# A change to a kernel

A Trainium2 kernel in raw Bass. Each change is traced through the code before it is run; then its result is given, and at the end why.

## The inputs

From the reference program:

~~~python
D_MODEL = 1024
BATCH = 1
SEQ = 1024
DEPTH = 2
DEC_BATCH = 8
DEC_SEQ = 1
PAST_LEN = 4096
PAGE_SIZE = 128
MIX_W = D_MODEL
MLA_V = 128
MLA_W = D_MODEL // 2
MLA_HEADS = MLA_W // MLA_V
MLA_NOPE = 128
MLA_ROPE = 64
MLA_QK = MLA_NOPE + MLA_ROPE
Q_LORA = (3 * D_MODEL) // 8
KV_LORA = D_MODEL // 4
ROPE_THETA = 10000.0
ATTN_SCALE = MLA_QK ** -0.5
Q_BLOCK = 128
RWKV_W = D_MODEL // 4
RWKV_HEAD = 64
RWKV_HEADS = RWKV_W // RWKV_HEAD
DECAY_LORA = 64
ICLR_LORA = 64
SHIFT_W = 3 * RWKV_W + DECAY_LORA + ICLR_LORA
GN_EPS = 64e-5
GM_W = D_MODEL // 4
GM_GROUPS = 4
GM_GROUP_W = GM_W // GM_GROUPS
CHUNK = 128
IN_SPLITS = (Q_LORA, KV_LORA, MLA_ROPE, MLA_W, SHIFT_W, RWKV_W, GM_W, GM_W, GM_W)
IN_W = Q_LORA + KV_LORA + MLA_ROPE + MLA_W + SHIFT_W + RWKV_W + 3 * GM_W
RMS_EPS = 1e-6
kernel_name = "hybrid_mla_rwkv7_gmlp_step"
F32 = jnp.float32
~~~

The reference program's inputs, by name, type and shape:

~~~text
x_prompt: float32 [1, 1024, 1024]
x_sample: float32 [8, 1, 1024]
c_prompt: float32 [1, 1024]
c_sample: float32 [8, 1024]
cache_ckv: float32 [2, 320, 128, 256]
cache_kpe: float32 [2, 320, 128, 64]
page_table: int32 [8, 32]
state_wkv: float32 [2, 8, 4, 64, 64]
state_shift: float32 [2, 8, 896]
w_ada: float32 [2, 1024, 3072]
b_ada: float32 [2, 3072]
norm_pre_g: float32 [2, 1024]
norm_post_g: float32 [2, 1024]
w_in: float32 [2, 1024, 3136]
q_norm_g: float32 [2, 384]
kv_norm_g: float32 [2, 256]
w_uq: float32 [2, 384, 4, 192]
w_uk: float32 [2, 256, 4, 128]
w_uv: float32 [2, 256, 4, 128]
rw_mu: float32 [2, 896]
rw_w0: float32 [2, 256]
rw_w_decay_up: float32 [2, 64, 256]
rw_a0: float32 [2, 256]
rw_w_a_up: float32 [2, 64, 256]
rw_k_k: float32 [2, 256]
rw_k_a: float32 [2, 256]
rw_r_k: float32 [2, 4, 64]
rw_lnx_g: float32 [2, 256]
rw_lnx_b: float32 [2, 256]
gm_ln_g: float32 [2, 256]
gm_ln_b: float32 [2, 256]
gm_w_s: float32 [2, 4, 128, 128]
gm_b_s: float32 [2, 4, 128]
w_out: float32 [2, 1024, 1024]
~~~

## The kernel

This version passes the check below. Parts that the changes do not touch are left out, as marked.

~~~python
import itertools
from contextlib import ExitStack
import numpy as np
import concourse.bass as bass
from concourse import mybir
F32 = mybir.dt.float32
I32 = mybir.dt.int32
ALU = mybir.AluOpType
ACT = mybir.ActivationFunctionType
AX = mybir.AxisListType
P = 128
D = 1024
KT = D // P
S = 1024
NS = 8
T = S + NS
NT = S // P
DEPTH = 2
H = 4
# ... lines 20 to 78 left out
def bass_hybrid_trunk(nc, a):
    with ExitStack() as ctx:
# ... lines 81 to 87 left out
        PB = ctx.enter_context(nc.psum_tensor("PB", [P, 8, 512], F32))
        R0 = sb("R0", [P, 8 * T])
        R1 = sb("R1", [P, 4 * 1032])
        R2 = sb("R2", [P, 10 * T])
        R3 = sb("R3", [P, 15416])
        R4 = sb("R4", [P, 7 * (T + 1)])
        WUQ = sb("WUQ", [P, 2304])
# ... lines 95 to 121 left out
        mixT = R0[:].rearrange("p (k t) -> p k t", t=T)
        hT = R2[:, 0:8 * T].rearrange("p (k t) -> p k t", t=T)
        xt = R3[:, 0:9 * D].rearrange("p (t d) -> p t d", d=D)
        ring = R1[:, 0:4096].rearrange("p (s k c) -> p s k c", s=4, c=P)
        pT = R4[:].rearrange("p (j t) -> p j t", t=T + 1)
# ... lines 127 to 133 stand in the diff
        wukT = R3[:, 10288:10288 + 1024].rearrange("p (h r) -> p h r", r=KVL)
        kpeT = R3[:, 14384:14384 + T]
        ckvT = R2[:, 8 * T:10 * T].rearrange("p (k t) -> p k t", t=T)
# ... lines 137 to 142 left out
        wuq = WUQ[:].rearrange("p (k c) -> p k c", c=768)
        vraw = WUQ[:].rearrange("p (t c) -> p t c", c=256)
# ... lines 145 to 167 left out
        with nc.Fori(0, DEPTH) as layer:
# ... lines 169 to 189 left out
            ms = small[:, 9:18]
            rx = small[:, 18:27]
            mhalf = small[:, 27:60]
            cP = WUQ[:, 0:256].rearrange("p (k m) -> p k m", m=32)
            am = WUQ[:, 256:1280].rearrange("p (r c) -> p r c", r=2)
            with nc.Block() as block:
# ... lines 196 to 206 left out
                def _(pe):
                    pe.wait_ge(cp_ready, 1)
                    def products(k):
                        pe.wait_ge(ada_in[k % NADA], 16 * (k // NADA + 1))
                        for n in range(6):
                            o = 32 * (n % 4)
                            mm = pe.matmul(PB[o:o + 32, 6 * (n // 4), :], cP[:, k, :], ada[k % NADA][:, n * 512:(n + 1) * 512],
                                           start=(k == 0), stop=(k == KT - 1), skip_group_check=True)
# ... lines 215 to 238 left out
                def _(pool):
                    pool.wait_ge(ms_ready, 1)
                    pool.tensor_tensor(rx, ms, mhalf[:, 0:9], ALU.pow).then_inc(rx_ready, 1)
                @block.vector
                def _(dve):
# ... lines 244 to 247 left out
                    dve.tensor_scalar(ms, ss, 1.0 / D, 1e-6, ALU.mult, ALU.add).then_inc(ms_ready, 1)
# ... lines 249 to 277 left out
                def _(act):
                    act.wait_ge(s_init, 48)
                    for t in range(9):
                        n = P if t < NT else NS
                        sq = act.activation(R2[0:n, t * D:(t + 1) * D], xt[0:n, t, :], ACT.Square, accum_out=ss[0:n, t:t + 1])
# ... lines 283 to 302 left out
            sm_free = sem("sm_free")
# ... lines 304 to 325 left out
            zt = R1[:, 0:512].rearrange("p (s f t) -> p s f t", s=2, f=2)
            big = [f"q{i}" for i in range(3)] + [f"qn{i}" for i in range(4)] + [f"k{i}" for i in range(4)] \
# ... lines 328 to 334 stand in the diff
            smlno = {n: i for i, n in enumerate(sml)}
            blkno = {n: i for i, (n, _, _) in enumerate(BLOCKS)}
            rows = lambda t: P if t < NT else NS
            cols = lambda t: slice(t * P, t * P + rows(t))
            bigbank = lambda n: PB[:, 3 * (bigno[n] % 2):3 * (bigno[n] % 2) + 3, 0:CH]
            smlbank = lambda *n: PB[:, 6 + smlno[n] % 2, :]
            with nc.Block() as block:
# ... lines 342 to 384 left out
                def _(pe):
# ... lines 386 to 388 left out
                    def free_small(*n):
                        if smlno[n] >= 2:
                            pe.wait_ge(sm_free, smlno[n] - 1)
# ... lines 392 to 403 left out
                    for t in range(9):
                        free_small("kv", t)
                        for k in range(KT):
                            mm = pe.matmul(smlbank("kv", t)[0:rows(t), 0:KVW], hT[:, k, cols(t)], wkv_in[:, k, :],
# ... lines 408 to 411 left out
                    for t in range(8):
                        for k in range(3):
                            pe.matmul(smlbank("ssq", 0)[:, t:t + 1], mixT[:, k, cols(t)], ones[:, 0:1], start=(k == 0), stop=(k == 2))
                    for k in range(3):
                        mm = pe.matmul(smlbank("ssq", 0)[:, 8:16], ones, mixT[:, k, S:T], start=(k == 0), stop=(k == 2))
# ... lines 417 to 425 left out
                    def q_rotary(t):
                        free_small("qp", t)
                        for k in range(3):
                            mm = pe.matmul(smlbank("qp", t)[0:rows(t), 0:256], qd[:, k, cols(t)], wuq[:, k, 512:768],
                                           start=(k == 0), stop=(k == 2))
                        mm.then_inc(sm_full, 1)
                    def q_turn(t):
                        free_small("qt", t)
                        pe.wait_ge(qr_done, t + 1)
                        for f in range(2):
                            mm = pe.transpose(smlbank("qt", t)[:, f * P:f * P + rows(t)], qtmp[0:rows(t), t % 2, 0, f * P:(f + 1) * P],
                                              ident[0:rows(t), 0:rows(t)])
                        mm.then_inc(sm_full, 1)
                    q_rotary(0)
                    for t in range(1, 9):
                        q_rotary(t)
# ... lines 442 to 448 stand in the diff
                        pe.wait_ge(ckv_fin, t + 1)
                        for j in range(2):
                            pe.transpose(smlbank("kt", t)[:, j * P:j * P + rows(t)], kvraw[0:rows(t), t, j * P:(j + 1) * P],
                                         ident[0:rows(t), 0:rows(t)])
                        pe.transpose(smlbank("kt", t)[:, 2 * P:2 * P + rows(t)], kpeo[0:rows(t), t, :],
                                     ident[0:rows(t), 0:rows(t)]).then_inc(sm_full, 1)
                    pe.wait_ge(s_w, 16 * 13)
                    pe.wait_ge(sm_free, smlno[("kt", 8)] + 1)
# ... lines 457 to 465 left out
                    for r in range(2):
                        for h in range(H):
                            mm = pe.matmul(smlbank("qabs", 0)[:, r * 32 + h * 8:r * 32 + h * 8 + 8], wukT[:, h, r * P:(r + 1) * P],
                                           qT[:, h, S:T], start=True, stop=True)
                    mm.then_inc(sm_full, 1)
                    free_small("qps", 0)
                    for h in range(H):
                        mm = pe.transpose(smlbank("qps", 0)[:, h * 8:h * 8 + 8], qdup[:, h].rearrange("p w c -> p (w c)"), ident[0:NS, 0:NS])
                    mm.then_inc(sm_full, 1)
                    for t in range(8):
                        free_small("v", t)
                        for k in range(2):
                            mm = pe.matmul(smlbank("v", t), ckvT[:, k, cols(t)], wuv[:, k, :], start=(k == 0), stop=(k == 1))
# ... lines 479 to 484 left out
                    for t in range(9):
                        free_small("gv", t)
                        for k in range(KT):
                            for j, i in enumerate((i0, i1)):
                                mm = pe.matmul(smlbank("gv", t)[0:rows(t), j * P:(j + 1) * P], hT[:, k, cols(t)], ring[:, i % 4, k, :],
                                               start=(k == 0 and j == 0), stop=(k == KT - 1), skip_group_check=True)
# ... lines 491 to 495 left out
                    for t in range(8):
                        free_small("z", t)
                        for g in range(4):
                            r = (g % 2) * 64
                            mm = pe.matmul(smlbank("z", t)[r:r + 64, (g // 2) * P:(g // 2 + 1) * P], vraw[:, t, g * 64:(g + 1) * 64],
                                           wsT[:, g, :], start=(g < 2), stop=True, skip_group_check=True)
                        mm.then_inc(sm_full, 1)
                    free_small("zs", 0)
                    for f in range(2):
                        mm = pe.transpose(smlbank("zs", 0)[:, f * NS:(f + 1) * NS], vraw[0:NS, 8, f * P:(f + 1) * P], ident[0:NS, 0:NS])
                    mm.then_inc(sm_full, 1)
                @block.scalar
                def _(act):
                    def full(n):
                        act.wait_ge(big_full, bigno[n] + 1)
                    for f in range(3):
                        full(f"q{f}")
                        act.activation(mixT[:, f, :].rearrange("p (c t) -> p c t", c=3), bigbank(f"q{f}"), ACT.Square)
                        act.activation(qd[:, f, :].rearrange("p (c t) -> p c t", c=3), bigbank(f"q{f}"), ACT.Identity,
                                       scale=vec[:, V_QN + f:V_QN + f + 1]).then_inc(big_free, 1)
                    for t in range(9):
# ... lines 517 to 519 left out
                        sq = act.activation(R2[:, 8 * T + (t % 8) * KVL:8 * T + (t % 8 + 1) * KVL], kvraw[:, t, 0:KVL], ACT.Square, accum_out=sskv[:, t:t + 1])
                    sq.then_inc(sskv_done, 1)
                    for h in range(H):
                        full(f"qn{h}")
                        act.activation(qT[:, h, :].rearrange("p (c t) -> p c t", c=3), bigbank(f"qn{h}"), ACT.Identity).then_inc(big_free, 1)
                    for h in range(H):
                        full(f"k{h}")
                        b = 3 * (bigno[f"k{h}"] % 2)
                        act.activation(kT[:, h, :].rearrange("p (c t) -> p c t", c=2), PB[:, b:b + 2, :], ACT.Identity).then_inc(big_free, 1)
                    for n, to in [(f"g{i}", mixT[:, i, :]) for i in range(4)] + [(f"gg{i}", mixT[:, 6 + i, :]) for i in range(2)]:
                        full(n)
                        act.activation(to.rearrange("p (c t) -> p c t", c=3), bigbank(n), ACT.Silu).then_inc(big_free, 1)
# ... lines 532 to 539 left out
                    for f in range(2):
                        full(f"rg{f}")
                        act.activation(mixT[:, 4 + f, :].rearrange("p (c t) -> p c t", c=3), bigbank(f"rg{f}"), ACT.Silu).then_inc(big_free, 1)
                @block.gpsimd
                def _(pool):
# ... lines 545 to 558 left out
                    for f in range(2):
                        pool.wait_ge(big_free, bigno[f"gu{f}"] + 1)
                        pool.tensor_tensor(mixT[:, 6 + f, :], mixT[:, 6 + f, :], uT[:, f, :], ALU.mult).then_inc(u_done, 1)
# ... lines 562 to 568 left out
                def _(dve):
# ... lines 570 to 580 left out
                    for t in range(9):
                        full("kv", t)
                        dve.tensor_copy(kvraw[0:rows(t), t, :], smlbank("kv", t)[0:rows(t), 0:KVW]).then_inc(sm_free, 1)
                        dve.drain().then_inc(kv_done, 1)
                    full("ssq", 0)
                    dve.tensor_scalar(msq, smlbank("ssq", 0)[:, 0:16], 1.0 / QL, 1e-6, ALU.mult, ALU.add).then_inc(sm_free, 1)
# ... lines 587 to 594 left out
                    def rotate(t):
                        full("qp", t)
                        n = rows(t)
                        if t >= 2:
                            dve.wait_ge(sm_full, smlno[("qt", t - 2)] + 1)
                        x = smlbank("qp", t)[0:n, 0:256].rearrange("p (h w c) -> p h w c", h=H, w=2)
# ... lines 601 to 606 left out
                        dve.tensor_tensor(B[:, :, 1], x[:, :, 0], r[:, 64:96].unsqueeze(1).broadcast_to([n, H, 32]), ALU.mult).then_inc(sm_free, 1)
# ... lines 608 to 612 left out
                                dve.tensor_copy(qdup[:, :, w], qtmp[0:n, 0, 0].rearrange("p (h c) -> p h c", h=H))
                            dve.drain()
# ... lines 615 to 626 stand in the diff
                        dve.tensor_copy(ckvT[:, :, cols(t)], k3[:, 0:2, 0:rows(t)])
                        if t == 8:
                            dve.tensor_copy(knt[:], k3[:, :, 0:NS])
                        dve.tensor_copy(kpeT[:, cols(t)], k3[:, 2, 0:rows(t)]).then_inc(sm_free, 1)
                    dve.wait_ge(big_free, bigno["qn3"] + 1)
                    dve.tensor_tensor(qT[:, :, S:T], qT[:, :, S:T], rqs.unsqueeze(1).broadcast_to([P, H, NS]), ALU.mult).then_inc(qs_done, 1)
                    full("qabs", 0)
                    dve.tensor_copy(qabs[:].rearrange("p r (b h) -> p r h b", h=H),
                                    smlbank("qabs", 0)[:, 0:64].rearrange("p (r h b) -> p r h b", r=2, h=H)).then_inc(sm_free, 1)
                    full("qps", 0)
                    dve.tensor_tensor(qps[:].rearrange("p b h -> p h b"), smlbank("qps", 0)[:, 0:32].rearrange("p (h b) -> p h b", h=H),
                                      rqs.unsqueeze(1).broadcast_to([P, H, NS]), ALU.mult).then_inc(sm_free, 1)
                    for t in range(8):
                        full("v", t)
                        dve.tensor_copy(vv[:, t, :], smlbank("v", t)).then_inc(sm_free, 1)
                    for t in range(9):
                        full("gv", t)
                        dve.tensor_copy(vraw[0:rows(t), t, :], smlbank("gv", t)[0:rows(t), 0:256]).then_inc(sm_free, 1)
# ... lines 645 to 655 left out
                    for t in range(8):
                        full("z", t)
                        dve.tensor_tensor(zt[:, t % 2], smlbank("z", t)[:, 0:256].rearrange("p (f c) -> p f c", f=2), bsB[:], ALU.add).then_inc(sm_free, 1)
                        dve.drain()
                        dve.tensor_tensor(mixT[:, 6:8, cols(t)], mixT[:, 6:8, cols(t)], zt[:, t % 2], ALU.mult)
                    full("zs", 0)
                    for f in range(2):
                        dve.tensor_scalar(zt[:, 0, f, 0:NS], smlbank("zs", 0)[:, f * NS:(f + 1) * NS], vec[:, V_W00 + f:V_W00 + f + 1],
                                          vec[:, V_B0 + f:V_B0 + f + 1], ALU.mult, ALU.add)
                    dve.drain()
                    dve.tensor_tensor(mixT[:, 6:8, S:T], mixT[:, 6:8, S:T], zt[:, 0, :, 0:NS], ALU.mult)
            s_sh = sem("s_sh")
            sc_full = sem("sc_full")
            nb_ready = sem("nb_ready")
            ex_done = sem("ex_done")
            pr_ready = sem("pr_ready")
            pt_full = sem("pt_full")
            pt_done = sem("pt_done")
            pv_full = sem("pv_full")
            pv_done = sem("pv_done")
# ... lines 676 to 683 left out
            b_done = sem("b_done")
            rk_done = sem("rk_done")
# ... lines 686 to 693 stand in the diff
            mxr, nbr = small[:, 139:171], small[:, 171:203]
# ... lines 695 to 708 stand in the diff
                + [("bo", f, c) for f in range(2) for c in range(3)]
            uno = {u: i for i, u in enumerate(UN)}
# ... lines 711 to 714 left out
            with nc.Block() as block:
                @block.sync
                def _(sp):
                    sp.dma_start(dram("shift"), pT[:, :, S:T + 1]).then_inc(s_sh, 16)
# ... lines 719 to 739 stand in the diff
                        pe.wait_ge(pr_ready, n + 1)
                        for j in range(i + 1):
# ... lines 742 to 755 stand in the diff
                            pe.wait_ge(rd_done, u)
                        if w == "bo":
# ... lines 758 to 764 left out
                        else:
                            if u == 6:
                                pe.wait_ge(ra_done, 2)
# ... lines 768 to 799 stand in the diff
                            act.activation(X[:, f, 0:S], X[:, f, 0:S], ACT.Exp, scale=-KAPPA).then_inc(ea_done, 1)
                            return
                        act.wait_ge(rd_done, 24)
                        act.wait_ge(cm_done, f + 1)
                        act.activation(X[:, 2 + f, 0:S], X[:, f, 0:S], ACT.Exp, scale=KAPPA).then_inc(ea_done, 1)
                        act.activation(decs[:, f, :], X[:, f, S:T], ACT.Exp, scale=-KAPPA)
# ... lines 806 to 818 stand in the diff
                            act.wait_ge(mx_done, 7)
                            act.activation(q_(6)[0:64, :], q_(6)[0:64, :], ACT.Tanh).then_inc(ra_done, 1)
# ... lines 821 to 848 left out
                        pool.tensor_tensor(A2[:, f, 0:S], A2[:, f, 0:S], X[:, 2 + f, 0:S], ALU.mult)
                    pool.drain()
# ... lines 851 to 858 stand in the diff
                        dve.drain()
                        dve.tensor_reduce(mxr[:, n:n + 1], src, AX.X, ALU.max)
# ... lines 861 to 876 stand in the diff
                        dve.scalar_tensor_tensor(q_(j), X[:, j % 4, :], vec[:, V_MU + j:V_MU + j + 1], q_(j), ALU.mult, ALU.add).then_inc(mx_done, 1)
                    def key_gain(f):
# ... lines 879 to 896 left out
                    def unit(w, f, c):
# ... lines 898 to 900 left out
                        else:
                            to = {"ss": A3, "w": X, "a": A2}[w]
                            dve.tensor_copy(to[:, f, chunk(c)], PB[:, 7, 0:CH]).then_inc(rd_done, 1)
# ... lines 904 to 912 left out
                    def log_decay(f):
# ... lines 914 to 919 left out
                        dve.drain()
                        dve.tensor_tensor(cend[:, f, :].unsqueeze(2), x[:, :, HC - 1:HC], cmid[:, f, :].unsqueeze(2), ALU.subtract)
# ... lines 922 to 937 stand in the diff
                            key_gain(n - 7)
                        if N_SS + 3 <= n < N_SS + 9:
# ... lines 940 to 942 left out
                        if n in (N_Z + 8, N_Z + 9):
# ... lines 944 to 956 stand in the diff
            pg_in = [sem(f"pg_in{i}") for i in range(QS)]
# ... lines 958 to 1006 left out
            Bm = R2[:, o4:o4 + 640].rearrange("p (n d c) -> p n d c", n=LEVELS, d=4)
            Tm, Tc, XX, Lo = (R2[:, o4 + o:o4 + o + P].rearrange("p (d c) -> p d c", d=4) for o in (640, 768, 896, 1024))
            Zs, Sg = (R2[:, o4 + o:o4 + o + P].rearrange("p (f v) -> p f v", f=2) for o in (1152, 1280))
            PT = R2[:, o4 + 1408:o4 + 1920].rearrange("p (s m) -> p s m", s=4)
            ssv, stm = (R2[:, o4 + o:o4 + o + 1024].rearrange("p (v k) -> p v k", k=64) for o in (1920, 2944))
            svrow = R2[0:NS, o4 + 1920:o4 + 1920 + 1536]
# ... lines 1013 to 1020 left out
            KTr = WUQ[:, 0:2048].rearrange("p (n j c) -> p n j c", n=4, j=16)
            osb = WUQ[:, 0:256]
            nU = WUQ[:, 2048:2304].rearrange("p (c f v) -> p c f v", c=2, f=2)
# ... lines 1024 to 1029 left out
            qslot = lambda q: R3[:, (q % QS) * QW:(q % QS + 1) * QW].rearrange("p (s c) -> p s c", c=KW)
# ... lines 1031 to 1051 left out
            with nc.Block() as block:
# ... lines 1053 to 1072 left out
                def _(pe):
# ... lines 1074 to 1080 left out
                    for q in range(4):
                        for c in range(4):
                            pe.matmul(PB[32 * c:32 * c + 32, 4, q * 64:(q + 1) * 64], ident[:, 32 * q:32 * q + 32], qa,
                                      start=True, stop=True, skip_group_check=True)
                    for w in range(2):
                        pe.matmul(PB[0:32, 4, 320:328], qabs[:, w, :], knt[:, w, :], start=(w == 0), stop=False, skip_group_check=True)
                    pe.matmul(PB[0:32, 4, 320:328], qk, knt[0:64, 2, :], start=False, stop=True, skip_group_check=True)
                    for w in range(2):
                        for c in range(4):
                            mm = pe.matmul(PB[32 * c:32 * c + 32, 4, 256 + 32 * w:288 + 32 * w], ident[0:64, 32 * w:32 * w + 32], qk,
                                           start=True, stop=True, skip_group_check=True)
                    mm.then_inc(q4_full, 1)
                    hp = (slice(0, 64), slice(64, 128))
                    qp = [slice(32 * q, 32 * q + 32) for q in range(4)]
                    heads = [(d, d // 2, d % 2, w) for d in range(4) for w in range(2)]
                    def prepare(p, n):
# ... lines 1097 to 1099 left out
                        at = lambda c, lo=0, w=HC: slice(p * P + c * HC + lo, p * P + c * HC + lo + w)
                        at1 = lambda c: slice(p * P + c * HC + 1, p * P + c * HC + HC + 1)
                        if n == "MA":
                            if p >= 1:
                                pe.wait_ge(ty_done, p)
                            for d, c, f, _ in heads[::2]:
                                for w in range(2):
                                    pe.matmul(B[64 * w:64 * w + 32, 0, d, :], A2[hp[w], f, at(c, 0, 32)], A1[hp[w], f, at(c)],
                                              start=True, stop=True, skip_group_check=True)
                                    pe.matmul(B[64 * w + 32:64 * w + 64, 0, d, 0:32], A2[hp[w], f, at(c, 32, 32)], A1[hp[w], f, at(c, 32, 32)],
                                              start=True, stop=True, skip_group_check=True)
                            for d, c, f, w in heads:
                                mm = pe.matmul(B[hp[w], 1, d, :], A2[hp[w], f, at(c)], pT[hp[w], f, at1(c)],
                                               start=True, stop=True, skip_group_check=True)
                            mm.then_inc(ma_full, 1)
                        elif n == "AK":
                            if p >= 1:
                                pe.wait_ge(oo_done, p)
                            for d, c, f, w in heads:
                                pe.matmul(B6[hp[w], d, 0, :], pT[hp[w], 2 + f, at1(c)], A1[hp[w], f, at(c)],
                                          start=True, stop=True, skip_group_check=True)
                            for d, c, f, w in heads:
                                mm = pe.matmul(B6[hp[w], d, 1, :], pT[hp[w], 2 + f, at1(c)], pT[hp[w], f, at1(c)],
                                               start=True, stop=True, skip_group_check=True)
                            mm.then_inc(ak_full, 1)
                        elif n == "TA":
                            pe.wait_ge(ak_done, p + 1)
                            T6 = PB[:, 6, :].rearrange("p (v d c) -> p v d c", v=2, d=4)
                            for d, c, f, w in heads:
                                pe.matmul(T6[hp[w], 0, d, :], A2[hp[w], f, at(c)], i64[hp[w], :], start=True, stop=True, skip_group_check=True)
                            for d, c, f, w in heads:
                                mm = pe.matmul(T6[hp[w], 1, d, :], pT[hp[w], 2 + f, at1(c)], i64[hp[w], :], start=True, stop=True, skip_group_check=True)
                            mm.then_inc(ta_full, 1)
                        elif n == "TB":
                            pe.wait_ge(ta_done, p + 1)
                            for d, c, f, w in heads:
                                mm = pe.matmul(PB[hp[w], 6, d * HC:(d + 1) * HC], pT[hp[w], 4 + f, at1(c)], i64[hp[w], :],
                                               start=True, stop=True, skip_group_check=True)
                            mm.then_inc(tb_full, 1)
                        elif n == "X5":
                            pe.wait_ge(tm_done, LEVELS * p + LEVELS)
                            pe.wait_ge(lo_done, p + 1)
                            for d in range(4):
                                for w in range(2):
                                    mm = pe.matmul(B32[qp[2 * w + 1], d, :], Lo[qp[2 * w], d, :], Tm[qp[2 * w], d, :],
                                                   start=True, stop=True, skip_group_check=True, tile_position=(64 * w, 64 * w + 32))
                            mm.then_inc(x_full, 1)
                        elif n == "Y5":
                            pe.wait_ge(x_done, LEVELS * p + LEVELS)
                            for d in range(4):
                                for w in range(2):
                                    pe.matmul(B32[qp[2 * w], d, :], XX[qp[2 * w + 1], d, :], Tc[qp[2 * w + 1], d, :],
                                              start=True, stop=True, skip_group_check=True, tile_position=(64 * w + 32, 64 * w))
                                    mm = pe.matmul(B32[qp[2 * w + 1], d, :], Tm[qp[2 * w + 1], d, :], i32[qp[2 * w + 1], :],
                                                   start=True, stop=True, skip_group_check=True, tile_position=(64 * w + 32, 64 * w + 32))
                            mm.then_inc(y_full, 1)
                        elif n[0] == "X":
# ... lines 1157 to 1161 left out
                            for d in range(4):
                                for q in range(4):
                                    mm = pe.matmul(B32[qp[q], d, :], Bm[qp[q], lv, d, :], Tm[qp[q], d, :],
                                                   start=True, stop=True, skip_group_check=True, tile_position=(32 * q, 32 * q))
                            mm.then_inc(x_full, 1)
                        elif n[0] == "Y":
                            pe.wait_ge(x_done, LEVELS * p + int(n[1]))
                            for d in range(4):
                                for q in range(4):
                                    mm = pe.matmul(B32[qp[q], d, :], Tc[qp[q], d, :], XX[qp[q], d, :],
                                                   start=True, stop=True, skip_group_check=True, tile_position=(32 * q, 32 * q))
                            mm.then_inc(y_full, 1)
                    def follow(p, n):
# ... lines 1175 to 1180 left out
                        if n[0] == "Z":
                            pe.wait_ge(tb_done, p + 1)
                            pe.wait_ge(st_done, i + 1)
                            for f in range(2):
                                for w in range(2):
                                    pe.matmul(B[hp[w], f, :], AK[k][hp[w], 2 * c + f, 0, :], vt[hp[w], 2 * c + f, :],
                                              start=True, stop=False, skip_group_check=True)
# ... lines 1188 to 1219 left out
                    for h, what, g in plan:
# ... lines 1221 to 1225 left out
                        elif what == "S":
# ... lines 1227 to 1233 left out
                            for c in range(4):
                                for q in range(4):
                                    mm = pe.matmul(PB[qp[c], q, 0:P], Q4[qp[q], g, :], k[qp[q], c], start=(g == 0), stop=(g == NB - 1),
                                                   skip_group_check=True, tile_position=(32 * q, 32 * c))
# ... lines 1238 to 1258 left out
                        elif what == "FC":
# ... lines 1260 to 1263 left out
                            elif g == 2:
                                pe.wait_ge(cb_done, 2)
                                pe.matmul(PB[:, 4, 256:257], g128, ones[0:1, 0:1], start=True, stop=True, skip_group_check=True).then_inc(cb_full, 1)
                            elif g == 4:
                                pe.wait_ge(s_gs, 16)
                                pe.wait_ge(cb_done, 4)
                                pe.matmul(PB[:, 4, 258:259], gsum, gl, start=True, stop=True, skip_group_check=True).then_inc(cb_full, 1)
# ... lines 1271 to 1540 left out
            rows = lambda t: P if t < NT else NS
            cols = lambda t: slice(t * P, t * P + rows(t))
            with nc.Block() as block:
                @block.sync
                def _(sp):
# ... lines 1546 to 1551 left out
                    for t in ORD:
                        sp.wait_ge(y_done, pos[t] + 1)
                        sp.dma_start(a["x_stream"][bass.ds(layer + 1, 1), cols(t)].rearrange("l p d -> (l p) d"), xt[0:rows(t), t, :]).then_inc(s_y, 16)
# ... lines 1555 to 1669 left out
                def _(dve):
# ... lines 1671 to 1678 left out
                    def finish(u):
# ... lines 1680 to 1691 left out
                        dve.tensor_tensor(mixT[:, 4 + f, cc], mixT[:, 4 + f, cc], x, ALU.mult).then_inc(gn_done, 1)
# ... lines 1693 to 1793 left out
~~~

## The check

Each version is built for the chip and then run in the instruction-level simulator with its race detector on. The run must end, and the outputs must be finite and agree with the reference within bounds. A version can fail by a data race, a semaphore race, a deadlock, NaN or inf, wrong values, a read of memory that it has not written, or a refusal by the build. The simulator fills memory that was never written with NaN and refuses most reads of bytes that still belong to an earlier tile.

## Change 1, to the kernel above

~~~diff
--- before.py
+++ after.py
@@ -127,7 +127,7 @@
         ada = [R0[:, 0:3072], R0[:, 3072:6144], R4[:, 0:3072], R4[:, 3072:6144], R1[:, 0:3072]]
         NADA = len(ada)
         qT = R3[:, 0:4 * T].rearrange("p (h t) -> p h t", t=T)
-        qpeT = R3[:, 4128:4128 + 2 * T].rearrange("p (f t) -> p f t", t=T)
+        qpeT = R3[:, 4128:4128 + 2048].rearrange("p (f w i t) -> p f w i t", f=2, w=2, t=P)
         kT = R3[:, 6192:6192 + 4096].rearrange("p (h t) -> p h t", t=S)
         vv = R3[:, 10288:10288 + 4096].rearrange("p (t c) -> p t c", c=512)
         wkv_in = R3[:, 6192:6192 + 2560].rearrange("p (k c) -> p k c", c=KVW)
@@ -328,7 +328,7 @@
                 + [n for n, _, _ in BLOCKS if n[:2] in ("g0", "g1", "g2", "g3", "gg", "gu")] \
                 + [f"rw{i}" for i in range(7)] + ["rg0", "rg1"]
             sml = [("kv", t) for t in range(9)] + [("ssq", 0), ("qp", 0)] \
-                + [x for t in range(1, 9) for x in (("qp", t), ("qt", t - 1))] + [("qt", 8)] \
+                + [x for t in range(1, 9) for x in (("qp", t), ("qt", t - 1))] \
                 + [("kt", t) for t in range(9)] + [("qabs", 0), ("qps", 0)] + [("v", t) for t in range(8)] \
                 + [("gv", t) for t in range(9)] + [("z", t) for t in range(8)] + [("zs", 0)]
             bigno = {n: i for i, n in enumerate(big)}
@@ -442,7 +442,6 @@
                         if t % 2 == 1:
                             q_head(t // 2)
                         q_turn(t - 1)
-                    q_turn(8)
                     pe.wait_ge(kpe_fin, 1)
                     for t in range(9):
                         free_small("kt", t)
@@ -615,12 +614,14 @@
                         dve.scalar_tensor_tensor(kvraw[:, t, 0:KVL], kvraw[:, t, 0:KVL], rkv[:, t:t + 1], kvg, ALU.mult, ALU.mult).then_inc(ckv_fin, 1)
                     def turned(t):
                         full("qt", t)
-                        dve.tensor_copy(qpeT[:, :, cols(t)], smlbank("qt", t)[:, 0:256].rearrange("p (f c) -> p f c", f=2)[:, :, 0:rows(t)]).then_inc(sm_free, 1)
+                        to = slice(64 * (t % 2), 64 * (t % 2) + 64)
+                        for w in range(2):
+                            op = dve.tensor_copy(qpeT[to, :, w, t // 2, :], smlbank("qt", t)[64 * w:64 * w + 64, 0:256].rearrange("p (f c) -> p f c", f=2))
+                        op.then_inc(sm_free, 1)
                     rotate(0)
                     for t in range(1, 9):
                         rotate(t)
                         turned(t - 1)
-                    turned(8)
                     for t in range(9):
                         full("kt", t)
                         k3 = smlbank("kt", t)[:, 0:384].rearrange("p (j c) -> p j c", j=3)
@@ -686,8 +687,9 @@
             cm_done = sem("cm_done")
             ea_done = sem("ea_done")
             NI = NT * H
+            NU = NI // 2
             prob = R2[:, 4 * T:4 * T + 2048]
-            probT = R2[:, 4 * T + 2048:4 * T + 4096].rearrange("p (s j c) -> p s j c", s=2, c=P)
+            probT = [x.rearrange("p (j e c) -> p j e c", e=2, c=P) for x in (R2[:, 4 * T + 2048:4 * T + 4096], WUQ[:, 0:2048])]
             A1, A2, A3 = (R2[:, o:o + 2 * T].rearrange("p (f t) -> p f t", f=2) for o in (0, 2 * T, 8 * T))
             X = R1[:, 0:4 * T].rearrange("p (i t) -> p i t", t=T)
             q_ = lambda j: pT[:, j, 1:T + 1]
@@ -695,14 +697,16 @@
             Lr, rL = sm2[:, 0:32], sm2[:, 32:64]
             cmid, cend, e0 = (sm2[:, o:o + 2 * NCH].rearrange("p (f i) -> p f i", f=2) for o in (64, 96, 128))
             decs = sm2[:, 160:176].rearrange("p (f i) -> p f i", f=2)
-            NSM = 4 * H
-            back = lambda n: n - 4 if n < NSM else (NSM - 3, NSM - 1)[n - NSM] if n < NSM + 2 else n - 2
-            issued = lambda n: [m for m in range(NI) if max(0, back(m) + 1) == n]
-            s0 = lambda n: (n % 4) * 512 if n < NSM else (n % 2) * 1024
-            sbank = lambda n: PB[:, 0:4, :].rearrange("p b c -> p (b c)")[:, s0(n):s0(n) + (n // H + 1) * P]
-            pbuf = lambda n: prob[:, s0(n):s0(n) + (n // H + 1) * P]
-            tbank = lambda n, j: 4 + n % 2 if n < NSM else 4 + j // 4
-            ptc = lambda n: sum(1 if m // H < 4 else 2 for m in range(n))
+            NSM = NU // 2
+            IB = lambda n: 2 * (n // 8) + n % 2
+            HD = lambda u: u % 4
+            back = lambda u: u - 2 if u < NSM else u - 1
+            issued = lambda u: [m for m in range(NU) if max(0, back(m)) == u and m] if u else [m for m in range(1, NU) if back(m) <= 0]
+            s0 = lambda n: (n % 4) * 512 if n < 2 * NSM else (n % 2) * 1024
+            sbank = lambda n: PB[:, 0:4, :].rearrange("p b c -> p (b c)")[:, s0(n):s0(n) + (IB(n) + 1) * P]
+            pbuf = lambda n: prob[:, s0(n):s0(n) + (IB(n) + 1) * P]
+            tbank = lambda n, j: 4 + n % 2 if n < 2 * NSM else 4 + j // 4
+            ptc = lambda n: sum(1 if IB(m) < 4 else 2 for m in range(n))
             chunk = lambda c: slice(c * CH, (c + 1) * CH)
             UN = [("ss", f, c) for f in range(2) for c in range(3)] \
                 + [(w, f, c) for w in ("w", "a") for f in range(2) for c in range(3)] \
@@ -719,21 +723,23 @@
                     sp.wait_ge(s_sh, 16)
                 @block.tensor
                 def _(pe):
-                    def scores(n):
-                        i, h = n // H, n % H
-                        r, f = (h % 2) * 64, h // 2
-                        W = (i + 1) * P
-                        if back(n) >= 0:
-                            pe.wait_ge(ex_done, back(n) + 1)
-                        for c in range(0, W, 512):
-                            w = min(512, W - c)
-                            to = sbank(n)[:, c:c + w]
-                            pe.matmul(to, qT[:, h, i * P:(i + 1) * P], kT[:, h, c:c + w], start=True, stop=False)
-                            mm = pe.matmul(to, qpeT[r:r + 64, f, i * P:(i + 1) * P], kpeT[r:r + 64, c:c + w], start=False, stop=True)
-                        mm.then_inc(sc_full, 1)
+                    def scores(u):
+                        h = HD(u)
+                        if back(u) >= 0:
+                            pe.wait_ge(ex_done, 2 * back(u) + 2)
+                        W = [(IB(2 * u + e) + 1) * P for e in range(2)]
+                        for c in range(0, W[1], 512):
+                            part = [(e, IB(2 * u + e), min(512, W[e] - c)) for e in range(2) if W[e] > c]
+                            for e, i, w in part:
+                                pe.matmul(sbank(2 * u + e)[:, c:c + w], qT[:, h, i * P:(i + 1) * P], kT[:, h, c:c + w], start=True, stop=False)
+                            for e, i, w in part:
+                                r = e * 64
+                                mm = pe.matmul(sbank(2 * u + e)[:, c:c + w], qpeT[r:r + 64, h // 2, h % 2, i // 2, :], kpeT[r:r + 64, c:c + w],
+                                               start=False, stop=True)
+                        mm.then_inc(sc_full, 2)
                     def turn(n):
-                        i = n // H
-                        if n >= NSM:
+                        i = IB(n)
+                        if n >= 2 * NSM:
                             pe.wait_ge(pt_done, ptc(n))
                         elif n >= 2:
                             pe.wait_ge(pt_done, ptc(n - 1))
@@ -742,14 +748,16 @@
                             tr = pe.transpose(PB[:, tbank(n, j), (j % 4) * P:(j % 4 + 1) * P], pbuf(n)[:, j * P:(j + 1) * P], ident)
                             if j == i or j == 3:
                                 tr.then_inc(pt_full, 1)
-                    def outputs(n):
-                        i, h = n // H, n % H
-                        if n >= 1:
-                            pe.wait_ge(pv_done, n)
-                        pe.wait_ge(pt_done, ptc(n + 1))
+                    def outputs(u):
+                        i, h = IB(2 * u), HD(u)
+                        if u >= 1:
+                            pe.wait_ge(pv_done, u)
+                        pe.wait_ge(pt_done, ptc(2 * u + 2))
                         for j in range(i + 1):
-                            mm = pe.matmul(PB[:, 6, 0:P], vv[:, j, h * P:(h + 1) * P], probT[:, n % 2, j, :], start=(j == 0), stop=(j == i))
-                        mm.then_inc(pv_full, 1)
+                            pe.matmul(PB[:, 6, 0:2 * P], vv[:, j, h * P:(h + 1) * P], probT[u % 2][:, j].rearrange("p e c -> p (e c)"),
+                                      start=(j == 0), stop=False, skip_group_check=True)
+                        pe.matmul(PB[:, 6, P:2 * P], vv[:, i + 1, h * P:(h + 1) * P], probT[u % 2][:, i + 1, 1, :],
+                                  start=False, stop=True, skip_group_check=True).then_inc(pv_full, 1)
                     def unit(w, f, c):
                         u = uno[(w, f, c)]
                         if u:
@@ -768,32 +776,38 @@
                             r = 0 if w == "w" else 64
                             lhsT, rhs = rup[r:r + 64, f * P:(f + 1) * P], q_(6)[r:r + 64, chunk(c)]
                         pe.matmul(PB[:, 7, 0:CH], lhsT, rhs, start=True, stop=True).then_inc(ru_full, 1)
+                    scores(0)
                     for n in range(NI):
-                        for m in issued(n):
-                            scores(m)
+                        if n % 2 == 0:
+                            for m in issued(n // 2):
+                                scores(m)
                         turn(n)
-                        if n >= 1:
-                            outputs(n - 1)
+                        if n % 2 == 1 and n >= 3:
+                            outputs(n // 2 - 1)
                         for u in units_of(n):
                             unit(*UN[u])
-                    outputs(NI - 1)
+                    outputs(NU - 1)
                 @block.scalar
                 def _(act):
                     def exps(n):
-                        i = n // H
+                        i = IB(n)
                         act.wait_ge(nb_ready, n + 1)
-                        if back(n) >= 0:
-                            act.wait_ge(pt_full, ptc(back(n) + 1))
+                        if n // 2 > NSM:
+                            act.wait_ge(pt_full, ptc(n - 1))
+                        elif n // 2 == NSM:
+                            act.wait_ge(pt_full, ptc(n - n % 2))
+                        elif n >= 4:
+                            act.wait_ge(pt_full, ptc(n - 3))
                         act.activation(pbuf(n), sbank(n), ACT.Exp, bias=nbr[:, n:n + 1], scale=scq[:, i:i + 1],
                                        accum_out=Lr[:, n:n + 1]).then_inc(ex_done, 1)
                     def turned(n):
-                        i = n // H
-                        if n >= 2:
-                            act.wait_ge(pv_full, n - 1)
+                        i, u = IB(n), n // 2
+                        if u >= 2:
+                            act.wait_ge(pv_full, u - 1)
                         for j in range(0, i + 1, 4):
                             act.wait_ge(pt_full, ptc(n) + j // 4 + 1)
                             w = min(4, i + 1 - j)
-                            act.activation(probT[:, n % 2, j:j + w, :], PB[:, tbank(n, j), 0:w * P].rearrange("p (j c) -> p j c", c=P),
+                            act.activation(probT[u % 2][:, j:j + w, n % 2, :], PB[:, tbank(n, j), 0:w * P].rearrange("p (j c) -> p j c", c=P),
                                            ACT.Identity).then_inc(pt_done, 1)
                     def chunk_factors(f, part):
                         if part == 1:
@@ -806,13 +820,12 @@
                         act.activation(e0[:, f, :], cmid[:, f, :], ACT.Exp, scale=KAPPA)
                         act.activation(ecol[:, f, :], cend[:, f, :], ACT.Exp, scale=-KAPPA)
                         act.drain()
-                    for m in issued(0):
-                        exps(m)
+                    exps(0)
+                    exps(1)
                     for n in range(NI):
                         turned(n)
-                        if n >= 1:
-                            for m in issued(n):
-                                exps(m)
+                        for m in issued(n // 2):
+                            exps(2 * m + n % 2)
                         if n == N_SS + 2:
                             act.wait_ge(rd_done, 6)
                             act.activation(A3, A3, ACT.Sqrt).then_inc(ra_done, 1)
@@ -851,8 +864,8 @@
                 @block.vector
                 def _(dve):
                     def maxima(n):
-                        i = n // H
-                        dve.wait_ge(sc_full, n + 1)
+                        i = IB(n)
+                        dve.wait_ge(sc_full, n - n % 2 + 2)
                         src = sbank(n)
                         diag = src[:, i * P:(i + 1) * P]
                         dve.tensor_tensor(diag, diag, CST[:, C_NEG:C_NEG + P], ALU.add)
@@ -861,16 +874,15 @@
                         dve.drain()
                         dve.tensor_tensor(nbr[:, n:n + 1], mxr[:, n:n + 1], nscq[:, i:i + 1], ALU.mult).then_inc(nb_ready, 1)
                     def normalise(n):
-                        i = n // H
                         dve.wait_ge(ex_done, n + 1)
                         dve.reciprocal(rL[:, n:n + 1], Lr[:, n:n + 1])
                         dve.drain()
                         dve.tensor_scalar(pbuf(n), pbuf(n), rL[:, n:n + 1], None, ALU.mult).then_inc(pr_ready, 1)
-                    def gated(n):
-                        i, h = n // H, n % H
-                        dve.wait_ge(pv_full, n + 1)
-                        m = mixT[:, h, i * P:(i + 1) * P]
-                        dve.tensor_tensor(m, PB[:, 6, 0:P], m, ALU.mult).then_inc(pv_done, 1)
+                    def gated(u):
+                        i, h = IB(2 * u), HD(u)
+                        dve.wait_ge(pv_full, u + 1)
+                        m = mixT[:, h, i * P:(i + 2) * P]
+                        dve.tensor_tensor(m, PB[:, 6, 0:2 * P], m, ALU.mult).then_inc(pv_done, 1)
                     def mix(j):
                         dve.wait_ge(df_done, j + 1)
                         dve.wait_ge(s_sh, 16)
@@ -922,16 +934,17 @@
                         dve.drain()
                         dve.tensor_tensor(cend[:, f, 0:NCH - 1], cend[:, f, 0:NCH - 1], cmid[:, f, 1:NCH], ALU.add)
                         dve.tensor_tensor(x, x, cmid[:, f, :].unsqueeze(2).broadcast_to([P, NCH, HC]), ALU.subtract).then_inc(cm_done, 1)
-                    for m in issued(0):
-                        maxima(m)
-                    for m in issued(0):
-                        normalise(m)
+                    for e in range(2):
+                        maxima(e)
+                    for e in range(2):
+                        normalise(e)
                     for n in range(NI):
-                        if n >= 2:
-                            gated(n - 2)
-                        if n >= 1:
-                            for m in issued(n):
-                                maxima(m)
+                        if n % 2 == 0 and n >= 4:
+                            gated(n // 2 - 2)
+                        if n % 2 == 0:
+                            for m in issued(n // 2):
+                                for e in range(2):
+                                    maxima(2 * m + e)
                         if n < 7:
                             mix(n)
                         if n in (7, 8):
@@ -944,13 +957,12 @@
                             log_decay(n - N_Z - 8)
                         if n == N_E + 2:
                             factored(0)
-                        if n >= 1:
-                            for m in issued(n):
-                                normalise(m)
+                        for m in issued(n // 2):
+                            normalise(2 * m + n % 2)
                         for u in units_of(n):
                             unit(*UN[u])
-                    gated(NI - 2)
-                    gated(NI - 1)
+                    gated(NU - 2)
+                    gated(NU - 1)
                     factored(1)
             s_gs = sem("s_gs")
             s_kn = sem("s_kn")
~~~

### Trace

**Step 1. Hunks in order.**
- `qpeT` goes from 2·T = 2064 to 2048 columns of R3, viewed as (f, w, i, t).
- `sml` loses `("qt", 8)`, so every later small index drops by one (banks 6/7, `sm_full`, `sm_free`).
- PE drops `q_turn(8)`.
- DVE `turned(t)` becomes two 64-partition copies and `turned(8)` goes.
- `probT` becomes two 2048-column buffers, one in R2 and one in `WUQ[:, 0:2048]`. `NU` is added.
- `NSM`, `IB`, `HD`, `back`, `issued`, `s0`, `tbank` and `ptc` now work on pairs.
- PE `scores(u)`, `turn(n)`, `outputs(u)` and its main loop change (`sc_full` +2, `ex_done`, `pt_done`, `pv_full`).
- ACT `exps`, `turned` and its loop change.
- DVE `maxima`, `normalise`, `gated` and its loop change.

**Step 2. qpeT layout.** 2·2·4·128 = 2048, so columns 4128 to 6175, below `kT` at 6192. The qt bank holds head 2f+w at partitions 64w. It is copied to partitions 64·(t%2), slot `[:, w, t // 2]`. The reader uses `r = e * 64`, `h // 2, h % 2, i // 2`, with i%2 = e from `IB`. For u = 5, e = 1: n = 11, i = 3, h = 1, read at partitions 64..127, f 0, w 1, slot 1. `turned(3)` wrote exactly that. Both sides of the copy are [64, 2, 128], at starts 0 or 64, with one PSUM input. The Trainium skill gives element alignment and one PSUM tensor input, both kept; it states no rule against a copy whose output starts at other partitions. `kpeT` was already read in both halves against the same key.

**Step 3. Removal of qt 8.** Indices: kv 0..8, ssq 9, qp0 10, qp8 25, qt7 26, kt0 27, kt8 35, qabs 36, qps 37. PE and DVE both go qp8, qt7, kt0, so counts agree. Did the removed `qr_done` 9 wait protect `qdup` for the qps transposes? `free_small("qps", 0)` waits `sm_free` ≥ 36, which is kt8's release, behind `rotate(8)` and its drain on DVE. That closes it. `rotate(8)` waits for qt6, which still exists.

**Step 4. Space of probT.** R2 from 4T+2048 to 4T+4096 = 8224 stays below A3 at 8T = 8256. WUQ was `wuq`/`vraw` in the previous block. Other uses of it in this block, if any, lie in lines left out.

**Step 5. Lists.** NI = 32, NU = 16, NSM = 8. `back(1)` = -1, `back(2)` = 0, `back(3)` = 1, `back(7)` = 5, `back(8)` = 7. So `issued(0)` = [1, 2], `issued(1)` = [3], `issued(5)` = [7], `issued(6)` = [], `issued(7)` = [8], `issued(14)` = [15], `issued(15)` = []. Every unit 1..15 occurs once. The first list has two members, unlike the others.

**Step 6. Order of the exponentials.** ACT runs `exps(0)`, `exps(1)`, then for each n `turned(n)` and `for m in issued(n // 2): exps(2*m + n % 2)`.
- n = 0: `exps(2)`, `exps(4)`.
- n = 1: `exps(3)`, `exps(5)`.
- n = 2: `exps(6)`; n = 3: `exps(7)`.

So `ex_done` reaches 1..6 through tiles 0, 1, 2, 4, 3, 5. The count 4 is met by tile 4, not tile 3. Do the waits allow for this?

**Step 7. scores(3) against exps(3).** At n = 2 PE runs `scores(3)` with `pe.wait_ge(ex_done, 2 * back(u) + 2)` = 4. It writes tiles 6 and 7: `s0(7)` = 3·512, PSUM bank 3. Tile 3 also has `s0(3)` = 3·512, bank 3. `exps(3)` reads that bank on ACT after `turned(1)`. Value 4 is reached once `exps(4)` ends, before `exps(3)` need have started. PE's preceding instructions are the transposes of `turn(1)`; nothing there waits for ACT to finish tile 3. A PE write and an ACT read of bank 3 are therefore unordered.

**Step 8. normalise and turn.** DVE does `normalise(0)`, `normalise(1)` up front. At n = 0 it does `normalise(2)`, `normalise(4)`; at n = 1 `normalise(3)`, `normalise(5)`. `normalise(4)` waits `ex_done` ≥ 5, which includes tile 3. Could that wait deadlock? `exps(3)` needs `turned(1)`, hence `turn(1)`, hence `pr_ready` ≥ 2, already given. It proceeds. `pr_ready` goes 1..6 through tiles 0, 1, 2, 4, 3, 5.

PE's `turn(3)` waits `pe.wait_ge(pr_ready, n + 1)` = 4, met by `normalise(4)`. It then transposes `pbuf(3)` at `prob` columns 1536..2047. `normalise(3)` writes those columns in place later, after DVE's `mix(1)`. The other wait, `pt_done` ≥ `ptc(2)` = 2, concerns tiles 0 and 1 only. No line orders the read after the write, and the wait is passed before `normalise(3)` is even issued.

**Step 9. Later trips.** `maxima` runs 2, 3, 4, 5 in order, so `nb_ready` counts match. From `issued(1)` on each list has at most one unit, so the order is 6, 7, 8, 9 and counts match tiles again. At the switch, `scores(8)` waits `ex_done` ≥ 16, all small tiles. Large tiles 16 and 17 use banks 0-1 and 2-3. `exps(16)` waits `pt_full` ≥ `ptc(16)`, with every small tile turned. `exps(18)` waits `ptc(17)`, so tile 16 has left its buffer half.

**Step 10. outputs.** Bank 6 gets [P, 256]; the first matmul has `start=True` over all 256 columns, j = 0..i add, then columns 128..255 get block i+1. `has_written` is set by then, so that part adds. `probT[u % 2]` reuse is held by `pv_full` ≥ u-1. For the last unit `gated(15)` covers blocks 6 and 7 of head 3. These are sound.

**Step 11. Weighing.** The fault lies in the interleave of `issued(0)` = [1, 2] with the parity split. Steps 7 and 8 both give accesses with no order. The `scores(3)` write to bank 3 comes earliest in PE's stream; the `turn(3)` read against `normalise(3)` is unordered on every schedule. Unnormalised probabilities would also make values wrong, but the race detector should meet the conflict first. All increments of each count come from one in-order engine, so a semaphore race is less likely. The forecast is a data race in the attention block.

Verdict before the run: it fails with a data race (chance of passing: 4 in 100).

### Result

The version failed with a data race.

~~~text
PsumBankConflict: PSUM bank conflict (core 0): PE WRITE(PB) and the earlier Activation READ(PB) both use PSUM bank 3, partitions 0-31, and nothing orders them: the earlier instruction is Activation instruction #70 and engine PE is only synchronized with Activation instructions through #68.
Prior Instruction I-2620 : ACT Activation wait:S[nb_ready]>=4 out=[dt.float32@R2_set+5664:[[10320, 128], [1, 256]], dt.float32@sm2_set+3:[[176, 128], [1, 1]]] in=[dt.float32@PB_set+1536:[[4096, 128], [1, 256]], dt.float32@small_set+174:[[256, 128], [1, 1]], dt.float32@small_set+124:[[256, 128], [1, 1]], 0] func=ActivationFunctionType.Exp  update:S[ex_done]++1
Current Instruction I-2145 :  PE Matmult out=[dt.float32@PB_set+1536:[[4096, 128], [1, 256]]] in=[dt.float32@R3_set+9264:[[15416, 128], [1, 256]], dt.float32@R3_set+3224:[[15416, 128], [1, 128]]] start_tensor_calc=True stop_tensor_calc=False tile_size=(128, 128) tile_position=(0, 0) 
~~~

## Trying a fix

Step 7 found it: column 174 of `small` is 171 + 3, so I-2620 is `exps(3)` reading bank 3, and I-2145 is the `scores(3)` write of tile 7. Count 4 then covers only #68. Issuing unit 1 before the loop restores tile order there and for step 8's `pr_ready`.

~~~diff
--- before.py
+++ after.py
@@ -702,5 +702,5 @@
             HD = lambda u: u % 4
             back = lambda u: u - 2 if u < NSM else u - 1
-            issued = lambda u: [m for m in range(NU) if max(0, back(m)) == u and m] if u else [m for m in range(1, NU) if back(m) <= 0]
+            issued = lambda u: [m for m in range(2, NU) if back(m) == u]
             s0 = lambda n: (n % 4) * 512 if n < 2 * NSM else (n % 2) * 1024
             sbank = lambda n: PB[:, 0:4, :].rearrange("p b c -> p (b c)")[:, s0(n):s0(n) + (IB(n) + 1) * P]
@@ -778,4 +778,5 @@
                         pe.matmul(PB[:, 7, 0:CH], lhsT, rhs, start=True, stop=True).then_inc(ru_full, 1)
                     scores(0)
+                    scores(1)
                     for n in range(NI):
                         if n % 2 == 0:
@@ -796,5 +797,5 @@
                             act.wait_ge(pt_full, ptc(n - 1))
                         elif n // 2 == NSM:
-                            act.wait_ge(pt_full, ptc(n - n % 2))
+                            act.wait_ge(pt_full, ptc(n - 2 + n % 2))
                         elif n >= 4:
                             act.wait_ge(pt_full, ptc(n - 3))
@@ -821,6 +822,6 @@
                         act.activation(ecol[:, f, :], cend[:, f, :], ACT.Exp, scale=-KAPPA)
                         act.drain()
-                    exps(0)
-                    exps(1)
+                    for m in range(4):
+                        exps(m)
                     for n in range(NI):
                         turned(n)
@@ -935,7 +936,7 @@
                         dve.tensor_tensor(cend[:, f, 0:NCH - 1], cend[:, f, 0:NCH - 1], cmid[:, f, 1:NCH], ALU.add)
                         dve.tensor_tensor(x, x, cmid[:, f, :].unsqueeze(2).broadcast_to([P, NCH, HC]), ALU.subtract).then_inc(cm_done, 1)
-                    for e in range(2):
+                    for e in range(4):
                         maxima(e)
-                    for e in range(2):
+                    for e in range(4):
                         normalise(e)
                     for n in range(NI):
~~~

Every list now holds at most one unit, so `ex_done`, `nb_ready` and `pr_ready` count tiles in order. `exps(16)` waited for `turn(15)`, one trip ahead, likely a deadlock if `units_of(14)` holds two units. Its columns 0 to 639 overlap tiles 12 and 13 only, so `ptc(14)` suffices, and `exps(17)` keeps `ptc(16)`. The prologue needs no later work. Left-out uses of `WUQ` and left-out schedule constants remain the main risk. Chance of passing: 80 in 100.

The patched version passed the check.

The run confirms the order of tiles 0 to 3 for bank 3 and `pr_ready`; it was not run on a chip. The patch cures the fault. It gives up some interleaving: `exps(2)` and `exps(3)` now precede `turned(0)`, and `normalise(2)` and `normalise(3)` now precede `mix(0)`. The same six maxima precede `mix(0)` in both versions. The deadlock guess about `units_of(14)` rests on left-out lines; no run tested that wait's edit alone.

## Why change 1 failed

The deciding rule is in the message and in the Trainium skill's PSUM page: two engines on one bank and quadrant must be ordered. Before the change, exponentials were issued in tile order, so `back(n) + 1` named the right tile. A chip can meet this fault: overlap there raises `PSUM_COLLISION` and most colliding reads return wrong data.

The trace in hindsight. Steps 5 to 7 decided it. One detail is false: step 8 gives `pbuf(3)` the columns 1536..2047, but `IB(3)` is 1, so it is 256 wide and covers 1536..1791. The argument of that step does not depend on it. Step 4 left other uses of `WUQ` to unprinted lines. Step 8's second fault, `turn(3)` reading `pbuf(3)` without waiting for `normalise(3)`, follows from the code but was not run to a message. The patched version lacks it, because tiles 0 to 3 are normalised in order before the loop. The pass also leaves the qpeT layout, the dropped qt 8 and the shared bank 6 accumulation without a simulator complaint.

To carry over. When one list drives a loop split by parity, write out the actual issue order for a list with two members, and check that each wait on a running count still names the tile whose bank or buffer is reused.
